# A change to a kernel

A Trainium2 kernel in Tile. Each change is traced through the code before it is run; then its result is given, and at the end why.

## The inputs

From the reference program:

~~~python
D_MODEL = 1024
BATCH = 1
SEQ = 2048
DEPTH = 1
GLA_HEADS = 4
GLA_DK = 64
GLA_DV = 128
GLA_QK_WIDTH = GLA_HEADS * GLA_DK
GLA_WIDTH = GLA_HEADS * GLA_DV
GATE_RANK = 16
GATE_NORMALIZER = 16.0
CHUNK = 64
CONV_WIDTH = D_MODEL // 2
CONV_GROUPS = 8
CONV_K = 3
MIX_WIDTH = GLA_WIDTH + CONV_WIDTH
D_FF = int(math.ceil(8 * D_MODEL / 3 / 256) * 256)
NORM_EPS = 1e-6
COL_Q = GLA_QK_WIDTH
COL_K = GLA_QK_WIDTH
COL_V = GLA_WIDTH
COL_G = GLA_WIDTH
COL_A = GATE_RANK
COL_CB = CONV_WIDTH
COL_CC = CONV_WIDTH
COL_CH = CONV_WIDTH
IN_COLS = COL_Q + COL_K + COL_V + COL_G + COL_A + COL_CB + COL_CC + COL_CH
kernel_name = "hymba_gla_shortconv_block"
_drawn_inputs = setup_inputs
def setup_inputs(seed: int = 0) -> dict:
    key = jax.random.key(seed)
    ks = jax.random.split(key, 16)
    f32 = jnp.float32
    n = lambda k, shape, scale: (jax.random.normal(k, shape, f32) * scale)
    return {
        "x": n(ks[0], (BATCH, SEQ, D_MODEL), 1.0),
        "norm1_g": 1.0 + n(ks[1], (DEPTH, D_MODEL), 0.02),
        "w_in": n(ks[2], (DEPTH, D_MODEL, IN_COLS), D_MODEL ** -0.5),
        "w_gate_up": n(ks[3], (DEPTH, GATE_RANK, GLA_QK_WIDTH), GATE_RANK ** -0.5),
        "b_gate": n(ks[4], (DEPTH, GLA_QK_WIDTH), 0.01),
        "gla_norm_g": 1.0 + n(ks[5], (DEPTH, GLA_DV), 0.02),
        "conv_w": n(ks[6], (DEPTH, CONV_K, CONV_WIDTH), CONV_K ** -0.5),
        "w_out": n(ks[7], (DEPTH, MIX_WIDTH, D_MODEL), MIX_WIDTH ** -0.5),
        "norm2_g": 1.0 + n(ks[8], (DEPTH, D_MODEL), 0.02),
        "w_ffn_gate": n(ks[9], (DEPTH, D_MODEL, D_FF), D_MODEL ** -0.5),
        "w_ffn_up": n(ks[10], (DEPTH, D_MODEL, D_FF), D_MODEL ** -0.5),
        "w_ffn_down": n(ks[11], (DEPTH, D_FF, D_MODEL), D_FF ** -0.5),
        "norm_f_g": 1.0 + n(ks[12], (D_MODEL,), 0.02),
    }
def setup_inputs(seed=0):
    import zlib
    import numpy as np
    out = dict(_drawn_inputs(seed))
    spreads = {}
    factors = {'b_gate': 8.0, 'gla_norm_g': 6.834, 'norm2_g': 4.98, 'norm_f_g': 2.887}
    for name, (base, spread) in spreads.items():
        noise = np.random.default_rng([zlib.crc32(name.encode()), seed]).standard_normal(out[name].shape)
        drawn = base * np.exp(spread * noise) if base else spread * noise
        out[name] = __import__('jax').numpy.asarray(drawn.astype(out[name].dtype))
    for name, factor in factors.items():
        out[name] = (out[name] * factor).astype(out[name].dtype)
    return out
~~~

## The kernel

This version passes the check below.

~~~python
from contextlib import ExitStack
from itertools import chain
import concourse.bass as bass
import concourse.tile as tile
from concourse import mybir
from concourse._compat import with_exitstack
from concourse.masks import make_identity
F32 = mybir.dt.float32
F32R = mybir.dt.float32r
U32 = mybir.dt.uint32
AF = mybir.ActivationFunctionType
ALU = mybir.AluOpType
PSUM = bass.MemoryType.PSUM
DRAM = bass.MemoryType.DRAM
P = 128
D = 1024
SEQ = 2048
PB = 512
NB = SEQ // PB
KD = D // P
PT = PB // P
HEADS = 4
DFF = 2816
NF = DFF // P
GROUPS = (0, 2, 5, 8)
LAST_GROUP = GROUPS[-1]
EPS = 1e-6
PRODUCTS = [
    ("A11", "B11"), ("S2", "T2"), ("S1", "T1"), ("S3", "T3"),
    ("A12", "B21"), ("A22", "T4"), ("S4", "B22"),
]
C_G1, C_G2, C_GF, C_BG, C_GN, C_CW = 0, 8, 16, 24, 26, 27
N_SMALL = 39
@with_exitstack
def tile_hymba_block(ctx, tc, x, xt, win, wa, wgu, wout, wffn, wdown, wdown_first, small, out):
    nc = tc.nc
    act, dve, pool, pe = nc.scalar, nc.vector, nc.gpsimd, nc.tensor
    def pool_of(name, bufs, **kw):
        return ctx.enter_context(tc.tile_pool(name=name, bufs=bufs, **kw))
    const = pool_of("const", 1)
    opp = pool_of("opp", 28)
    rawp = pool_of("rawp", 2)
    wqp = pool_of("wqp", 4)
    tp = pool_of("tp", 9)
    bx = pool_of("bx", 11)
    tiny = pool_of("tiny", 2)
    ps = pool_of("ps", 8, space=PSUM)
    dram = pool_of("dram", 1, space=DRAM)
    ident = const.tile([P, P], F32, name="ident")
    make_identity(nc, ident)
    ones = const.tile([P, P], F32, name="ones")
    dve.memset(ones[:], 1.0)
    mask = const.tile([P, 2, P], F32, name="mask")
    dve.memset(mask[:], 1.0)
    pool.affine_select(
        out=mask[:], in_=mask[:], compare_op=ALU.is_ge, fill=0.0, base=0,
        pattern=[[0, 2], [1, P]], channel_multiplier=-1,
    )
    one_t = ones[:, 0:1]
    sml = const.tile([P, N_SMALL], F32, name="sml")
    nc.sync.dma_start(sml[:], small)
    wgu_sb = const.tile([P, 256], F32, name="wgu_sb")
    wa_sb = const.tile([P, KD, 32], F32, name="wa_sb")
    scores = const.tile([P, HEADS, P], F32, name="scores")
    dve.memset(scores[:], 0.0)
    carry = const.tile([P, HEADS, P], F32, name="carry")
    dve.memset(carry[:], 0.0)
    state = [const.tile([P, P], F32, name=f"state{i}") for i in range(2)]
    halo = const.tile([P, 4, 2], F32, name="halo")
    dve.memset(halo[:], 0.0)
    def scratch(name, n):
        return [
            [dram.tile([P, PB], F32, name=f"{name}{b}_{i}") for i in range(n)] for b in range(NB)
        ]
    s_kq, s_d, s_v, s_g = scratch("sk", 4), scratch("sd", 2), scratch("sv", 4), scratch("sg", 4)
    s_mix, s_x1 = scratch("sm", 4), scratch("sx", KD)
    s_act = [
        [
            {
                n: dram.tile([P, PB], F32, name=f"sa{half}_{m}_{n}")
                for n in ("B11", "B12", "B21", "B22", "T1", "T2", "T3", "T4")
            }
            for m in range(NF // 2)
        ]
        for half in range(2)
    ]
    s_gla = [dram.tile([P, HEADS, PB], F32, name=f"sgla{b}") for b in range(NB)]
    s_rb = [dram.tile([P, PB], F32, name=f"srb{b}") for b in range(NB)]
    def col(c):
        return sml[:, c : c + 1]
    def bank(name="mm"):
        return ps.tile([P, PB], F32, name=name, tag="mm")
    def tt(name):
        return tp.tile([P, PB], F32, name=name, tag="t")
    def bt(name, shape=(P, PB)):
        return bx.tile(list(shape), F32, name=name, tag="b")
    def load(dst, src):
        return nc.sync.dma_start(dst, src)
    def store(dst, src):
        nc.scalar.dma_start(dst, src)
    last_hi, marks = [], [None]
    def split(src, hi, lo):
        last_hi[:] = [act.activation(hi, src, AF.Copy)]
        return dve.tensor_tensor(lo, src, hi.bitcast(F32), ALU.subtract)
    def rsqrt(y, v, l, y0):
        act.activation(l, v, AF.Ln)
        act.activation(y0, l, AF.Exp, scale=-0.5)
        dve.tensor_tensor(l, y0, y0, ALU.mult)
        dve.scalar_tensor_tensor(l, l, -0.5, v, ALU.mult, ALU.mult)
        dve.scalar_tensor_tensor(y, l, 1.5, y0, ALU.add, ALU.mult)
    def column_rstd(ssq, n):
        tot = bank("tot")
        pe.matmul(tot[:], ones[:], ssq[:], start=True, stop=True)
        finish_rstd(ssq, tot, n)
        return ssq
    def finish_rstd(v, tot, n):
        l, y0 = bt("l"), bt("y0")
        dve.tensor_scalar(v[:], tot[:], 1.0 / n, EPS, ALU.mult, ALU.add)
        rsqrt(v[:], v[:], l[:], y0[:])
    background = []
    pace = [0]
    def step():
        while background:
            try:
                next(background[0])
                return
            except StopIteration:
                background.pop(0)
    def tick():
        pace[0] += 1
        if pace[0] % 2 == 0:
            step()
    def drain_background(until=lambda: False):
        while background and not until():
            step()
    def split_op(src):
        o = opp.tile([P, 2, PB], F32R, name="op", tag="op")
        split(src, o[:, 0, :], o[:, 1, :])
        return o
    def no_operands():
        return {b: [] for _, b in PRODUCTS}
    def build(quad, ops, split_first=False):
        def put(n, src):
            ops[n].append(split_op(src[:]))
        def finish(k, t1, b12):
            b22 = quad(k + 4, 1)
            pool.tensor_tensor(t1[:], b22[:], t1[:], ALU.subtract)
            put("T2", t1)
            pool.tensor_tensor(b12[:], b22[:], b12[:], ALU.subtract)
            put("T3", b12)
            b21 = quad(k + 4, 0)
            put("B21", b21)
            pool.tensor_tensor(t1[:], t1[:], b21[:], ALU.subtract)
            put("T4", t1)
            put("B22", b22)
        if split_first:
            t1, b12 = [], []
            for k in range(4):
                t1.append(quad(k, 0))
                put("B11", t1[k])
            for k in range(4):
                b12.append(quad(k, 1))
                pool.tensor_tensor(t1[k][:], b12[k][:], t1[k][:], ALU.subtract)
                put("T1", t1[k])
            for k in range(4):
                finish(k, t1[k], b12[k])
            return
        for k in range(4):
            b11, b12 = quad(k, 0), quad(k, 1)
            t1 = bt("t1")
            put("B11", b11)
            pool.tensor_tensor(t1[:], b12[:], b11[:], ALU.subtract)
            put("T1", t1)
            finish(k, t1, b12)
    def build_first(quad, w, later):
        ops = {b: [] for _, b in PRODUCTS}
        h, o = {}, {}
        quarters = ("A11", "A12"), ("A21", "A22")
        los = []
        for j in range(2):
            for r in range(2):
                o[r, j] = bank()
            for k in range(KD):
                with ExitStack() as stack:
                    if len(los) > 1:
                        stack.enter_context(tc.issue_after(los[-2].ins))
                    h[k, j] = quad(k, j)
                x = opp.tile([P, 2, PB], F32R, name="op", tag="op")
                los.append(split(h[k, j][:], x[:, 0, :], x[:, 1, :]))
                if (j, k) == (0, 3):
                    rbs[1] = column_rstd(later, D)
                name = ("B11", "B12")[j] if k < 4 else ("B21", "B22")[j]
                ops.setdefault(name, []).append(x)
                c = slice(k % 4 * P, (k % 4 + 1) * P)
                for r in range(2):
                    q = w[quarters[r][k // 4]]
                    pe.matmul(o[r, j][:], q[:, 0, c], x[:, 0, :], start=k == 0, stop=False)
                    pe.matmul(o[r, j][:], q[:, 0, c], x[:, 1, :], start=False, stop=False)
                    pe.matmul(o[r, j][:], q[:, 1, c], x[:, 0, :], start=False, stop=k == KD - 1)
        for k in range(4):
            t1 = bt("t1")
            b11, b12, b21, b22 = h[k, 0], h[k, 1], h[k + 4, 0], h[k + 4, 1]
            for n, y, a, b in (
                ("T1", t1, b12, b11), ("T2", t1, b22, t1), ("T3", b12, b22, b12), ("T4", t1, t1, b21)
            ):
                pool.tensor_tensor(y[:], a[:], b[:], ALU.subtract)
                ops[n].append(split_op(y[:]))
        return ops, [(r, j, o[r, j], True) for j in range(2) for r in range(2)]
    def weight_quarter(src):
        n = src.shape[-1]
        h = wqp.tile([P, 2, PB], F32R, name="wq", tag="wq")[:, :, 0:n]
        split(src, h[:, 0, :], h[:, 1, :])
        return h
    def raw_weights(src):
        n = src.shape[-1]
        raw = rawp.tile([P, 4 * PB], F32, name="raw", tag="raw")[:, 0 : 4 * n]
        raw = raw.rearrange("p (a n) -> p a n", a=4)
        load(raw, src)
        return raw
    def unit_weights(src):
        raw = raw_weights(src)
        n = src.shape[-1]
        a11, a12, a22, a21 = [raw[:, i, :] for i in range(4)]
        s1 = rawp.tile([P, PB], F32, name="s1", tag="s1", bufs=1)[:, 0:n]
        w = {"A11": weight_quarter(a11)}
        pool.tensor_tensor(s1, a21, a22, ALU.add)
        pool.tensor_tensor(a21, a11, a21, ALU.subtract)
        pool.tensor_tensor(a11, s1, a11, ALU.subtract)
        w["S2"] = weight_quarter(a11)
        w["S1"] = weight_quarter(s1)
        w["S3"] = weight_quarter(a21)
        w["A12"] = weight_quarter(a12)
        w["A22"] = weight_quarter(a22)
        pool.tensor_tensor(a12, a12, a11, ALU.subtract)
        w["S4"] = weight_quarter(a12)
        return w
    def product_step(o, w, op, k, first):
        n = len(op)
        c = slice(k * P, (k + 1) * P)
        wh, wl = w[:, 0, c], w[:, 1, c]
        xh, xl = op[k][:, 0, :], op[k][:, 1, :]
        pe.matmul(o[:], wh, xh, start=first and k == 0, stop=False, skip_group_check=True)
        pe.matmul(o[:], wh, xl, start=False, stop=False, skip_group_check=True)
        return pe.matmul(o[:], wl, xh, start=False, stop=k == n - 1, skip_group_check=True)
    def unit(src, ops, wide=()):
        w = unit_weights(src)
        o = [None] * 7
        def mul(i, bank_of=None):
            if i in wide:
                return
            o[i] = bank() if bank_of is None else o[bank_of]
            n, m = PRODUCTS[i]
            for k in range(len(ops[m])):
                product_step(o[i], w[n], ops[m], k, bank_of is None)
            tick()
        for i in wide:
            o[i] = bank()
        for k in range(4 if wide else 0):
            for i in wide:
                n, m = PRODUCTS[i]
                product_step(o[i], w[n], ops[m], k, True)
            step()
        mul(0)
        p1 = tt("p1")
        act.activation(p1[:], o[0][:], AF.Copy)
        mul(1)
        u2 = tt("u2")
        marks.append(dve.tensor_tensor(u2[:], o[1][:], p1[:], ALU.add))
        mul(2)
        if wide:
            mul(3)
            dve.tensor_tensor(p1[:], u2[:], o[3][:], ALU.add)
        else:
            mul(3, 1)
            dve.tensor_tensor(p1[:], o[1][:], p1[:], ALU.add)
        c22 = tt("c22")
        dve.tensor_tensor(c22[:], o[2][:], p1[:], ALU.add)
        if wide:
            dve.tensor_tensor(u2[:], u2[:], o[2][:], ALU.add)
            mul(4)
            c11 = tt("c11")
            act.activation(c11[:], o[0][:], AF.Copy)
            dve.tensor_tensor(c11[:], o[4][:], c11[:], ALU.add)
        else:
            mul(4, 0)
            c11 = o[0]
        mul(5)
        dve.tensor_tensor(p1[:], p1[:], o[5][:], ALU.subtract)
        mul(6, None if wide else 2)
        dve.tensor_tensor(u2[:], u2[:], o[6 if wide else 2][:], ALU.add)
        return [(0, 0, c11, not wide), (1, 1, c22, False), (1, 0, p1, False), (0, 1, u2, False)]
    def settled(c, in_psum):
        if not in_psum:
            return c
        s = tt("c11")
        act.activation(s[:], c[:], AF.Copy)
        return s
    last_silu = []
    def silu(c, in_psum):
        s = tt("sg") if in_psum else c
        last_silu[:] = [act.activation(s[:], c[:], AF.Silu)]
        return s
    rbs = {}
    def row_stats(b):
        ssq = tiny.tile([P, PT, 2], F32, name="ssq", tag="ssq")
        for t in range(PT):
            for e in range(2):
                xn = bt("xn")
                r0 = b * PB + t * P
                load(xn[:], x[r0 : r0 + P, e * PB : (e + 1) * PB])
                act.activation(xn[:], xn[:], AF.Square, accum_out=ssq[:, t, e : e + 1])
            yield
        v, l, y0 = [tiny.tile([P, PT], F32, name=n, tag=n) for n in ("msq", "rl", "ry")]
        dve.tensor_tensor(v[:], ssq[:, :, 0], ssq[:, :, 1], ALU.add)
        dve.tensor_scalar(v[:], v[:], 1.0 / D, EPS, ALU.mult, ALU.add)
        rsqrt(v[:], v[:], l[:], y0[:])
        rb_ps = bank("rb_ps")
        for t in range(PT):
            rep = tiny.tile([P, P], F32, name="rep", tag="rep")
            dve.tensor_copy(rep[:], v[:, t : t + 1].to_broadcast([P, P]))
            pe.transpose(rb_ps[:, t * P : (t + 1) * P], rep[:], ident[:])
        rb = bt("rb2")
        act.activation(rb[:], rb_ps[:], AF.Copy)
        store(s_rb[b][:], rb[:])
    raws, first_weights, last_load = {}, {}, []
    def first_stats():
        for j in range(2):
            for k in range(KD):
                h = bt("h") if j else tt("h")
                raws[j, k] = h
                last_load[:] = [load(h[:], xt[j, :, k, :])]
            if j == 0:
                raw = raw_weights(win[0])
        ssq = [tiny.tile([P, PB], F32, name="rb2", tag="rb") for _ in range(2)]
        for j in range(2):
            for k in range(KD):
                if k == 0:
                    act.activation(ssq[j][:], raws[j, k][:], AF.Square)
                else:
                    q = opp.tile([P, 2, PB], F32, name="q", tag="op")
                    act.activation(q[:, 0, :], raws[j, k][:], AF.Square)
                    add = pool if j else dve
                    add.tensor_tensor(ssq[j][:], ssq[j][:], q[:, 0, :], ALU.add)
            if j == 0:
                rbs[0] = column_rstd(ssq[0], D)
                for n, i in (("A11", 0), ("A21", 3), ("A12", 1), ("A22", 2)):
                    first_weights[n] = weight_quarter(raw[:, i, :])
        return ssq[1]
    def scaled(src, g, rb, h=None):
        if h is None:
            h = bt("h")
            load(h[:], src)
        dve.scalar_tensor_tensor(h[:], h[:], g, rb[:], ALU.mult, ALU.mult)
        return h
    def build_h(half, later):
        a = [bank("a_ps") for _ in range(2)]
        for j in range(2):
            b = 2 * half + j
            if half:
                rbs[b] = tiny.tile([P, PB], F32, name="rb2", tag="rb")
                load(rbs[b][:], s_rb[b][:])
        def quad(k, j):
            h = scaled(
                xt[2 * half + j, :, k, :], col(C_G1 + k), rbs[2 * half + j],
                raws.get((2 * half + j, k)),
            )
            p0 = 32 * (k % 4)
            pe.matmul(
                a[j][p0 : p0 + 32, :], wa_sb[:, k, :], h[:], start=k < 4, stop=k >= 4,
                tile_position=(0, p0), skip_group_check=True,
            )
            return h
        first = None
        if half == 0:
            ops, first = build_first(quad, first_weights, later)
        else:
            ops = no_operands()
            build(quad, ops)
        a_sb = [bt("a_sb") for _ in range(2)]
        for j in range(2):
            act.activation(a_sb[j][:], a[j][:], AF.Copy)
            background.append(forget_gate(2 * half + j, a_sb[j]))
        return ops, first
    def forget_gate(b, a_sb):
        em, dn, el = [
            tiny.tile([P, 2, PT], F32, name=n, tag=n, bufs=4) for n in ("em", "dn", "el")
        ]
        for i in range(2):
            z = bank("z")
            pe.matmul(z[:], wgu_sb[:, i * P : (i + 1) * P], a_sb[:], start=True, stop=True)
            bg = col(C_BG + i)
            t1, t2 = bt("g1"), bt("g2")
            act.activation(t1[:], z[:], AF.Abs, bias=bg)
            dve.tensor_scalar(t2[:], z[:], bg, 0.0, ALU.add, ALU.min)
            act.activation(t1[:], t1[:], AF.Exp, scale=-1.0)
            act.activation(t1[:], t1[:], AF.Ln, bias=one_t)
            dve.tensor_tensor(t2[:], t2[:], t1[:], ALU.subtract)
            for t in range(PT):
                s = slice(t * P, (t + 1) * P)
                dve.tensor_tensor_scan(t1[:, s], ones[:], t2[:, s], 0.0, ALU.mult, ALU.add)
            bs = t1.rearrange("p (a b) -> p a b", b=P)
            dd = t2.rearrange("p (a b) -> p a b", b=P)
            act.activation(em[:, i, :], bs[:, :, 63], AF.Exp, scale=1.0 / 16.0)
            dve.tensor_tensor(dd, bs, bs[:, :, 63:64].to_broadcast([P, PT, P]), ALU.subtract)
            act.activation(el[:, i, :], dd[:, :, P - 1], AF.Exp, scale=1.0 / 16.0)
            dve.tensor_tensor(dn[:, i, :], em[:, i, :], el[:, i, :], ALU.mult)
            store(s_d[b][i][:], t2[:])
            yield
        decays[b] = em, dn, el
    def in_proj(half, ops, first):
        def units():
            for u in range(12):
                with ExitStack() as stack:
                    if half == 0 and u == 1:
                        stack.enter_context(tc.issue_after(last_load[0].ins))
                    yield first if u == 0 and first else unit(win[u], ops)
        units = units()
        for dst, i0 in ((s_kq, 0), (s_kq, 2), (s_v, 0), (s_v, 2)):
            for r, j, c, p in next(units):
                store(dst[2 * half + j][i0 + r][:], settled(c, p)[:])
        for i0 in (0, 2):
            for r, j, c, p in next(units):
                store(s_g[2 * half + j][i0 + r][:], silu(c, p)[:])
        background.append(gla_half(half))
        for i0 in (0, 2):
            cc = {(r, j): settled(c, p) for r, j, c, p in next(units)}
            ch = {(r, j): c for r, j, c, _ in next(units)}
            for r in range(2):
                i = i0 + r
                for j in range(2):
                    s = tp.tile([P, PB + 2], F32, name="u", tag="t")
                    dve.tensor_tensor(s[:, 2:], ch[r, j][:], cc[r, j][:], ALU.mult)
                    dve.tensor_copy(s[:, 0:2], halo[:, i, :])
                    dve.tensor_copy(halo[:, i, :], s[:, PB : PB + 2])
                    y = cc[r, j]
                    dve.tensor_scalar(y[:], s[:, 0:PB], col(C_CW + i), None, ALU.mult)
                    for n in (1, 2):
                        dve.scalar_tensor_tensor(
                            y[:], s[:, n : n + PB], col(C_CW + 4 * n + i), y[:], ALU.mult, ALU.add
                        )
            for r, j, c, _ in next(units):
                y = cc[r, j]
                dve.tensor_tensor(y[:], c[:], y[:], ALU.mult)
                store(s_mix[2 * half + j][i0 + r][:], y[:])
    def gla_half(half):
        chunks = [(b, t) for b in (2 * half, 2 * half + 1) for t in range(PT)]
        with tc.issue_after(last_silu[0].ins):
            tables = act.preload_act_table_set("natural_log_exp_and_others")
        with tc.issue_after(tables.ins):
            nxt = gla_load(*chunks[0])
        for n, (b, t) in enumerate(chunks):
            cur = nxt
            s = gla_scores(b, t, *cur)
            yield
            if n + 1 < len(chunks):
                nxt = gla_load(*chunks[n + 1])
            o = gla_outputs(b, t, *s)
            yield
            gla_finish(b, t, *o)
            done.add((b, t))
            yield
    decays = {}
    done = set()
    def gla_load(b, t):
        s = slice(t * P, (t + 1) * P)
        kq, e, vt, g = [bt(n, (P, 4, P)) for n in ("kq", "ee", "vt", "gt")]
        for dst, src in ((kq, s_kq[b]), (e[:, 2:4, :], s_d[b]), (vt, s_v[b]), (g, s_g[b])):
            for i, r in enumerate(src):
                load(dst[:, i, :], r[:, s])
        act.activation(e[:, 0:2, :], e[:, 2:4, :], AF.Exp, scale=-1.0 / 16.0)
        act.activation(e[:, 2:4, :], e[:, 2:4, :], AF.Exp, scale=1.0 / 16.0)
        dve.tensor_tensor(kq[:, 0:2, :], kq[:, 0:2, :], e[:, 0:2, :], ALU.mult)
        dve.scalar_tensor_tensor(
            kq[:, 2:4, :], kq[:, 2:4, :], 0.125, e[:, 2:4, :], ALU.mult, ALU.mult
        )
        return kq, e, vt, g
    def gla_scores(b, t, kq, kt, v, g):
        sc = [ps.tile([P, 2, P], F32, name="sc", tag="mm") for _ in range(2)]
        for i in range(2):
            for e in range(2):
                r = slice(64 * e, 64 * e + 64)
                pe.matmul(sc[e][:, i, :], kq[r, i, :], kq[r, 2 + i, :], start=True, stop=True)
        smv = scores.rearrange("p (i e) c -> p e i c", e=2)
        for e in range(2):
            dve.copy_predicated(smv[:, e], mask[:].bitcast(U32), sc[e][:])
        kt_ps = ps.tile([P, 2, P], F32, name="kt_ps", tag="mm")
        for i in range(2):
            pe.transpose(kt_ps[:, i, :], kq[:, i, :], ident[:])
        v_ps = ps.tile([P, HEADS, P], F32, name="v_ps", tag="mm")
        for h in range(HEADS):
            pe.transpose(v_ps[:, h, :], v[:, h, :], ident[:])
        act.activation(kt[:, 0:2, :], kt_ps[:], AF.Copy)
        act.activation(v[:], v_ps[:], AF.Copy)
        if b or t:
            em = decays[b][0]
            for h in range(HEADS):
                i, r = h // 2, slice(64 * (h % 2), 64 * (h % 2) + 64)
                act.activation(carry[r, h, :], state[i][r, :], AF.Copy, scale=em[r, i, t : t + 1])
        return kq, kt, v, g
    def gla_outputs(b, t, kq, kt, v, g):
        first = b == 0 and t == 0
        _, dn, el = decays[b]
        o = ps.tile([P, HEADS, P], F32, name="o_ps", tag="mm")
        for h in range(HEADS):
            pe.matmul(o[:, h, :], scores[:, h, :], v[:, h, :], start=True, stop=first)
            if not first:
                pe.matmul(o[:, h, :], kq[:, 2 + h // 2, :], carry[:, h, :], start=False, stop=True)
        if b < NB - 1 or t < PT - 1:
            kv = ps.tile([P, 2, P], F32, name="kv", tag="mm")
            for i in range(2):
                for e in range(2):
                    pe.matmul(
                        kv[64 * e : 64 * e + 64, i, :], kt[:, i, 64 * e : 64 * e + 64],
                        v[:, 2 * i + e, :], start=True, stop=True,
                    )
            for i in range(2):
                last = el[:, i, t : t + 1]
                if first:
                    dve.tensor_scalar(state[i][:], kv[:, i, :], last, None, ALU.mult)
                else:
                    kvs = tiny.tile([P, P], F32, name="kvs", tag="kvs")
                    dve.tensor_scalar(kvs[:], kv[:, i, :], last, None, ALU.mult)
                    dve.scalar_tensor_tensor(
                        state[i][:], state[i][:], dn[:, i, t : t + 1], kvs[:], ALU.mult, ALU.add
                    )
        ssq, l, y0 = [tiny.tile([P, HEADS], F32, name=n, tag=n) for n in ("hsq", "hl", "hy")]
        sq = tiny.tile([P, P], F32, name="sq", tag="rep")
        for h in range(HEADS):
            act.activation(sq[:], o[:, h, :], AF.Square, accum_out=ssq[:, h : h + 1])
        dve.tensor_scalar(ssq[:], ssq[:], 1.0 / P, EPS, ALU.mult, ALU.add)
        rsqrt(ssq[:], ssq[:], l[:], y0[:])
        osb = bt("osb", (P, HEADS, P))
        rs = ssq[:].rearrange("p (h c) -> p h c", c=1).to_broadcast([P, HEADS, P])
        dve.tensor_tensor(osb[:], o[:], rs, ALU.mult)
        return osb, g
    def gla_finish(b, t, osb, g):
        ot = ps.tile([P, HEADS, P], F32, name="ot", tag="mm")
        for h in range(HEADS):
            pe.transpose(ot[:, h, :], osb[:, h, :], ident[:])
        dve.scalar_tensor_tensor(osb[:], ot[:], col(C_GN), g[:], ALU.mult, ALU.mult)
        store(s_gla[b][:, :, t * P : (t + 1) * P], osb[:])
    def plain_weights(src, n):
        raw = rawp.tile([P, 4, PB], F32, name="raw", tag="raw")
        load(raw[:, 0:n, :], src)
        for i in range(n):
            h = weight_quarter(raw[:, i, :])
            for k in range(4):
                yield h[:, 0, k * P : (k + 1) * P], h[:, 1, k * P : (k + 1) * P]
    def sum_squares(ssq, y, first):
        if first:
            act.activation(ssq[:], y, AF.Square)
        else:
            q = tt("q")
            act.activation(q[:], y, AF.Square)
            pool.tensor_tensor(ssq[:], ssq[:], q[:], ALU.add)
    def build_mix(half):
        ops = []
        for k in range(KD):
            pair = []
            for j in range(2):
                b = 2 * half + j
                m = bt("m")
                load(m[:], s_gla[b][:, k, :] if k < HEADS else s_mix[b][k - HEADS][:])
                pair.append(split_op(m[:]))
            ops.append(pair)
        return ops
    def rb_later(ssq, b):
        for _ in range(4):
            yield
        rb = column_rstd(ssq, D)
        store(s_rb[b][:], rb[:])
        yield
    def out_proj(half, ops):
        ssq = [tiny.tile([P, PB], F32, name=f"ssx{j}", tag=f"ssx{j}", bufs=1) for j in range(2)]
        ws = chain.from_iterable(plain_weights(wout[u], 4) for u in range(4))
        for d0 in range(0, KD, 2):
            o = {(e, j): bank() for e in range(2) for j in range(2)}
            for k in range(KD):
                for e in range(2):
                    wh, wl = next(ws)
                    for j in range(2):
                        m = ops[k][j]
                        pe.matmul(o[e, j][:], wh, m[:, 0, :], start=k == 0, stop=False)
                        pe.matmul(o[e, j][:], wh, m[:, 1, :], start=False, stop=False)
                    for j in range(2):
                        pe.matmul(
                            o[e, j][:], wl, ops[k][j][:, 0, :], start=False, stop=k == KD - 1
                        )
                tick()
            for e in range(2):
                for j in range(2):
                    b, dt = 2 * half + j, d0 + e
                    y = tt("y")
                    load(y[:], xt[b, :, dt, :])
                    dve.tensor_tensor(y[:], y[:], o[e, j][:], ALU.add)
                    store(s_x1[b][dt][:], y[:])
                    sum_squares(ssq[j], y[:], dt == 0)
        for j in range(2):
            background.append(rb_later(ssq[j], 2 * half + j))
    def build_h2(half):
        rb = []
        for j in range(2):
            r = tiny.tile([P, PB], F32, name="rb2", tag="rb")
            load(r[:], s_rb[2 * half + j][:])
            rb.append(r)
        ops, before = no_operands(), marks[-3]
        def quad(k, j):
            with ExitStack() as stack:
                if before is not None:
                    stack.enter_context(tc.issue_after(before.ins))
                return scaled(s_x1[2 * half + j][k][:], col(C_G2 + k), rb[j])
        build(quad, ops, True)
        return ops
    def ffn_up(half, ops):
        for m in range(NF // 2):
            us = unit(wffn[2 * m], ops, range(7) if m == 0 else ())
            sg = {(r, j): silu(c, p) for r, j, c, p in us}
            for r, j, c, _ in unit(wffn[2 * m + 1], ops):
                s = sg[r, j]
                dve.tensor_tensor(s[:], c[:], s[:], ALU.mult)
            b11, b12, b21, b22 = [sg[r, j] for r in range(2) for j in range(2)]
            t1, t2, t3, t4 = [bt(n) for n in ("t1", "t2", "t3", "t4")]
            dst = s_act[half][m]
            for n, y in (("B11", b11), ("B21", b21), ("B22", b22), ("B12", b12)):
                if n != "B12" or half == 1 and m >= LAST_GROUP:
                    store(dst[n][:], y[:])
            for y, p, q in ((t1, b12, b11), (t2, b22, t1), (t3, b22, b12), (t4, t2, b21)):
                pool.tensor_tensor(y[:], p[:], q[:], ALU.subtract)
            background.insert(0, store_later(dst, zip(("T1", "T2", "T3", "T4"), (t1, t2, t3, t4))))
    def store_later(dst, values):
        for n, y in values:
            yield
            with tc.issue_after(last_hi[0].ins):
                store(dst[n][:], y[:])
    def act_op(half, m, n):
        a = bt("av")
        load(a[:], s_act[half][m][n][:])
        return split_op(a[:])
    def ffn_down(half):
        y = {}
        for u, m0 in enumerate(GROUPS):
            ms = range(m0, m0 + (3 if u else 2))
            last = m0 == LAST_GROUP
            if last:
                drain_background()
            ops = {n: [act_op(half, m, n) for m in ms] for _, n in PRODUCTS}
            if u == 0:
                for d in range(KD):
                    pair = opp.tile([P, 2, PB], F32, name="y", tag="op") if d < KD - 1 else None
                    for j in range(2):
                        y[d, j] = bt("y")[:] if pair is None else pair[:, j, :]
                        load(y[d, j], s_x1[2 * half + j][d][:])
            if last and half:
                ssq = [
                    tiny.tile([P, PB], F32, name=f"ssx{j}", tag=f"ssx{j}", bufs=1) for j in range(2)
                ]
            for d0 in range(0, KD, 2):
                src = wdown[4 * u - 4 + d0 // 2] if u else wdown_first[d0 // 2]
                if last and half and d0 == KD - 2:
                    last_unit(src, ops, [act_op(half, m, "B12") for m in ms], y, ssq)
                    break
                for r, j, c, p in unit(src, ops):
                    yy = y[d0 + r, j]
                    eng = dve if p or last and half and r != j else pool
                    eng.tensor_tensor(yy, c[:], yy, ALU.add)
                    if last and half:
                        sum_squares(ssq[j], yy, d0 == 0 and r == j)
                    elif last:
                        store(s_x1[2 * half + j][d0 + r][:], yy)
        if half == 0:
            background.append(finish_later(half))
    def finish_later(half):
        for j in range(2):
            ssq = tiny.tile([P, PB], F32, name="ssx0", tag="ssx0", bufs=1)
            for d in range(KD):
                y = bt("y")
                load(y[:], s_x1[2 * half + j][d][:])
                yield
                sum_squares(ssq, y[:], d == 0)
            yield
            rb = column_rstd(ssq, D)
            for d in range(KD):
                y = bt("y")
                load(y[:], s_x1[2 * half + j][d][:])
                yield
                dve.scalar_tensor_tensor(y[:], y[:], col(C_GF + d), rb[:], ALU.mult, ALU.mult)
                store(out[2 * half + j, :, d, :], y[:])
    def last_unit(src, ops, b12, y, ssq):
        raw = raw_weights(src)
        w = [weight_quarter(raw[:, i, :]) for i in (0, 1, 3, 2)]
        columns = (ops["B11"], ops["B21"]), (b12, ops["B22"])
        with tc.issue_after(last_hi[0].ins):
            act.preload_act_table_set("natural_log_exp_and_others")
        def norm(j, qs):
            tot = bank("tot")
            for i, q in enumerate(qs):
                pe.matmul(tot[:], ones[:], q[:], start=i == 0, stop=i == len(qs) - 1)
            finish_rstd(qs[0], tot, D)
        def scale(j, rb):
            for d in range(KD):
                yy = y[d, j]
                if d % 3 == 1:
                    act.activation(yy, yy, AF.Copy, scale=col(C_GF + d))
                    pool.tensor_tensor(yy, yy, rb[:], ALU.mult)
                else:
                    dve.scalar_tensor_tensor(
                        yy, yy, col(C_GF + d), rb[:], ALU.mult, ALU.mult
                    )
                load(out[2 + j, :, d, :], yy)
        qs = [ssq[:1], ssq[1:]]
        for j in range(2):
            for r in range(2):
                o = bank()
                with ExitStack() as stack:
                    if j or r:
                        stack.enter_context(tc.issue_after(done.ins))
                    for i in range(2):
                        for k in range(len(b12)):
                            done = product_step(o, w[2 * r + i], columns[j][i], k, i == 0)
                yy = y[KD - 2 + r, j]
                dve.tensor_tensor(yy, o[:], yy, ALU.add)
                q = tt("q")
                act.activation(q[:], yy, AF.Square)
                qs[j].append(q)
                if j and not r:
                    norm(0, qs[0])
        norm(1, qs[1])
        for j in range(2):
            scale(j, qs[j][0])
    act.preload_act_table_set("natural_log_exp_and_others")
    later = first_stats()
    load(wa_sb[:], wa)
    load(wgu_sb[:], wgu)
    for half in range(2):
        ops, first = build_h(half, later)
        if half == 0:
            background.extend([row_stats(2), row_stats(3)])
        in_proj(half, ops, first)
    for half in range(2):
        drain_background(lambda: (2 * half + 1, PT - 1) in done)
        out_proj(half, build_mix(half))
    for half in range(2):
        ffn_up(half, build_h2(half))
        ffn_down(half)
    drain_background()
_INS = ["x", "xt", "win", "wa", "wgu", "wout", "wffn", "wdown", "wdown_first", "small"]
_OUTS = [((NB, P, KD, PB), "float32")]
def _layout(i):
    import numpy as np
    c = np.ascontiguousarray
    x = np.asarray(i["x"])[0]
    w = np.asarray(i["w_in"])[0]
    q, k, v, g, a = 0, 256, 512, 1024, 1536
    cb, cc, ch = 1552, 2064, 2576
    def tiles(m, c0):
        return m[:, c0 : c0 + P].reshape(-1, P, P)
    def unit(m, c0, c1):
        t0, t1 = tiles(m, c0), tiles(m, c1)
        quads = [t0[:4], t0[4:], t1[4:], t1[:4]]
        return np.stack(quads).transpose(2, 0, 1, 3).reshape(P, 4, PB)
    win = [unit(w, s, s + P) for s in (k, q, v, v + 256, g, g + 256)]
    for i0 in (0, 256):
        win += [unit(w, s + i0, s + i0 + P) for s in (cc, ch, cb)]
    wa = np.zeros((P, KD, 32), w.dtype)
    wa[:, :, :16] = w[:, a : a + 16].reshape(KD, P, 16).transpose(1, 0, 2)
    wgu = np.zeros((4, 32, 256), w.dtype)
    wgu[:, :16] = np.asarray(i["w_gate_up"])[0]
    wg, wu = np.asarray(i["w_ffn_gate"])[0], np.asarray(i["w_ffn_up"])[0]
    ff = []
    for m in range(NF // 2):
        ff += [unit(s, 2 * m * P, (2 * m + 1) * P) for s in (wg, wu)]
    def stream(m, n, group):
        t = np.stack([tiles(m, d * P) for d in range(KD)])
        t = t.reshape(KD // group, group, -1, P, P).transpose(0, 2, 1, 3, 4).reshape(n, 16, P, P)
        return t.transpose(0, 2, 1, 3).reshape(n, P, 4, PB)
    wd = np.asarray(i["w_ffn_down"])[0]
    def down(m0, n):
        us = []
        for d0 in range(0, KD, 2):
            t0, t1 = [tiles(wd, (d0 + e) * P)[2 * m0 : 2 * (m0 + n)] for e in range(2)]
            us.append(np.stack([t0[0::2], t0[1::2], t1[1::2], t1[0::2]]))
        return np.stack(us).transpose(0, 3, 1, 2, 4).reshape(-1, P, 4, n * P)
    small = np.concatenate(
        [
            np.asarray(i["norm1_g"])[0].reshape(8, P),
            np.asarray(i["norm2_g"])[0].reshape(8, P),
            np.asarray(i["norm_f_g"]).reshape(8, P),
            np.asarray(i["b_gate"])[0].reshape(2, P),
            np.asarray(i["gla_norm_g"])[0].reshape(1, P),
            np.asarray(i["conv_w"])[0].reshape(12, P),
        ]
    ).T
    return {
        "x": c(x),
        "xt": c(x.reshape(NB, PB, KD, P).transpose(0, 3, 2, 1)),
        "win": c(np.stack(win)),
        "wa": wa,
        "wgu": wgu.reshape(P, 256),
        "wout": c(stream(np.asarray(i["w_out"])[0], 4, 2)),
        "wffn": c(np.stack(ff)),
        "wdown": c(np.concatenate([down(m0, 3) for m0 in (2, 5, 8)])),
        "wdown_first": c(down(0, 2)),
        "small": c(small),
    }
def kernel(**inputs):
    import numpy as _np
    import concourse.bacc as _bacc
    import concourse.tile as _tile
    from concourse import mybir as _mybir
    from concourse.bass_utils import run_bass_kernel_spmd as _run
    nc = _bacc.Bacc("TRN2", target_bir_lowering=False, num_devices=1)
    given = _layout(inputs)
    arrays, args = {}, []
    for name in _INS:
        a = given[name]
        arrays[f"in_{name}_dram"] = a
        args.append(
            nc.dram_tensor(
                f"in_{name}_dram", a.shape, _mybir.dt.from_np(a.dtype), kind="ExternalInput"
            ).ap()
        )
    for i, (shape, dtype) in enumerate(_OUTS):
        dt = _mybir.dt.from_np(_np.dtype(dtype))
        args.append(nc.dram_tensor(f"out_{i}_dram", shape, dt, kind="ExternalOutput").ap())
    with _tile.TileContext(nc, schedule_with_timeline_sim=True) as tc:
        tile_hymba_block(tc, *args)
    r = _run(nc, [arrays], core_ids=[0])
    o = r.results[0]["out_0_dram"]
    return o.transpose(0, 3, 2, 1).reshape(1, SEQ, D)
~~~

## The check

Each version is built for the chip and then run in the instruction-level simulator with its race detector on. The run must end, and the outputs must be finite and agree with the reference within bounds. A version can fail by a data race, a semaphore race, a deadlock, NaN or inf, wrong values, a read of memory that it has not written, or a refusal by the build. The simulator fills memory that was never written with NaN and refuses most reads of bytes that still belong to an earlier tile. Tile gives a tile its slot at its first write; tiles of one tag take their slots in the order in which the code first writes them, while other ready work may be reordered; a deadlock over slots is found when the kernel is built. The race detector takes semaphore waits and drains, with what follows from them, as order. Queue order serves between TensorE's matmuls and transposes, except in the row-tile case below; on another engine it does not order a compute instruction's write after an earlier compute instruction's read, whatever the distance. It also counts as data races, when nothing orders them, two engines on one PSUM bank and 32-partition quadrant, reads included; two matmuls from different row tiles of one tiling mode into one bank and quadrant; and two Pool instructions in which different Q7 cores both read or both write the same 16 partitions, the cores being counted from each operand's start partition. A wait on an engine's compute instruction covers its earlier compute instructions. Most reads of SBUF or PSUM bytes last written under another tensor's name are refused, padding included.

## Change 1, to the kernel above

~~~diff
--- before.py
+++ after.py
@@ -42,15 +42,18 @@
     rawp = pool_of("rawp", 2)
     wqp = pool_of("wqp", 4)
     tp = pool_of("tp", 9)
-    bx = pool_of("bx", 11)
     tiny = pool_of("tiny", 2)
     ps = pool_of("ps", 8, space=PSUM)
     dram = pool_of("dram", 1, space=DRAM)
-    ident = const.tile([P, P], F32, name="ident")
+    mixing = ExitStack()
+    mixer = mixing.enter_context(tc.tile_pool(name="mixer", bufs=1))
+    mtiny = mixing.enter_context(tc.tile_pool(name="mtiny", bufs=2))
+    bx = [mixing.enter_context(tc.tile_pool(name="bx", bufs=11)), None]
+    ident = mixer.tile([P, P], F32, name="ident")
     make_identity(nc, ident)
     ones = const.tile([P, P], F32, name="ones")
     dve.memset(ones[:], 1.0)
-    mask = const.tile([P, 2, P], F32, name="mask")
+    mask = mixer.tile([P, 2, P], F32, name="mask")
     dve.memset(mask[:], 1.0)
     pool.affine_select(
         out=mask[:], in_=mask[:], compare_op=ALU.is_ge, fill=0.0, base=0,
@@ -59,14 +62,14 @@
     one_t = ones[:, 0:1]
     sml = const.tile([P, N_SMALL], F32, name="sml")
     nc.sync.dma_start(sml[:], small)
-    wgu_sb = const.tile([P, 256], F32, name="wgu_sb")
-    wa_sb = const.tile([P, KD, 32], F32, name="wa_sb")
-    scores = const.tile([P, HEADS, P], F32, name="scores")
+    wgu_sb = mixer.tile([P, 256], F32, name="wgu_sb")
+    wa_sb = mixer.tile([P, KD, 32], F32, name="wa_sb")
+    scores = mixer.tile([P, HEADS, P], F32, name="scores")
     dve.memset(scores[:], 0.0)
-    carry = const.tile([P, HEADS, P], F32, name="carry")
+    carry = mixer.tile([P, HEADS, P], F32, name="carry")
     dve.memset(carry[:], 0.0)
-    state = [const.tile([P, P], F32, name=f"state{i}") for i in range(2)]
-    halo = const.tile([P, 4, 2], F32, name="halo")
+    state = [mixer.tile([P, P], F32, name=f"state{i}") for i in range(2)]
+    halo = mixer.tile([P, 4, 2], F32, name="halo")
     dve.memset(halo[:], 0.0)
     def scratch(name, n):
         return [
@@ -77,7 +80,7 @@
     s_act = [
         [
             {
-                n: dram.tile([P, PB], F32, name=f"sa{half}_{m}_{n}")
+                n: dram.tile([P, 2, PB], F32, name=f"sa{half}_{m}_{n}")
                 for n in ("B11", "B12", "B21", "B22", "T1", "T2", "T3", "T4")
             }
             for m in range(NF // 2)
@@ -93,7 +96,7 @@
     def tt(name):
         return tp.tile([P, PB], F32, name=name, tag="t")
     def bt(name, shape=(P, PB)):
-        return bx.tile(list(shape), F32, name=name, tag="b")
+        return bx[0].tile(list(shape), F32, name=name, tag="b")
     def load(dst, src):
         return nc.sync.dma_start(dst, src)
     def store(dst, src):
@@ -302,7 +305,7 @@
         return s
     rbs = {}
     def row_stats(b):
-        ssq = tiny.tile([P, PT, 2], F32, name="ssq", tag="ssq")
+        ssq = mtiny.tile([P, PT, 2], F32, name="ssq", tag="ssq")
         for t in range(PT):
             for e in range(2):
                 xn = bt("xn")
@@ -310,13 +313,13 @@
                 load(xn[:], x[r0 : r0 + P, e * PB : (e + 1) * PB])
                 act.activation(xn[:], xn[:], AF.Square, accum_out=ssq[:, t, e : e + 1])
             yield
-        v, l, y0 = [tiny.tile([P, PT], F32, name=n, tag=n) for n in ("msq", "rl", "ry")]
+        v, l, y0 = [mtiny.tile([P, PT], F32, name=n, tag=n) for n in ("msq", "rl", "ry")]
         dve.tensor_tensor(v[:], ssq[:, :, 0], ssq[:, :, 1], ALU.add)
         dve.tensor_scalar(v[:], v[:], 1.0 / D, EPS, ALU.mult, ALU.add)
         rsqrt(v[:], v[:], l[:], y0[:])
         rb_ps = bank("rb_ps")
         for t in range(PT):
-            rep = tiny.tile([P, P], F32, name="rep", tag="rep")
+            rep = mtiny.tile([P, P], F32, name="rep", tag="rep")
             dve.tensor_copy(rep[:], v[:, t : t + 1].to_broadcast([P, P]))
             pe.transpose(rb_ps[:, t * P : (t + 1) * P], rep[:], ident[:])
         rb = bt("rb2")
@@ -383,7 +386,7 @@
         return ops, first
     def forget_gate(b, a_sb):
         em, dn, el = [
-            tiny.tile([P, 2, PT], F32, name=n, tag=n, bufs=4) for n in ("em", "dn", "el")
+            mtiny.tile([P, 2, PT], F32, name=n, tag=n, bufs=4) for n in ("em", "dn", "el")
         ]
         for i in range(2):
             z = bank("z")
@@ -518,13 +521,13 @@
                 if first:
                     dve.tensor_scalar(state[i][:], kv[:, i, :], last, None, ALU.mult)
                 else:
-                    kvs = tiny.tile([P, P], F32, name="kvs", tag="kvs")
+                    kvs = mtiny.tile([P, P], F32, name="kvs", tag="kvs")
                     dve.tensor_scalar(kvs[:], kv[:, i, :], last, None, ALU.mult)
                     dve.scalar_tensor_tensor(
                         state[i][:], state[i][:], dn[:, i, t : t + 1], kvs[:], ALU.mult, ALU.add
                     )
-        ssq, l, y0 = [tiny.tile([P, HEADS], F32, name=n, tag=n) for n in ("hsq", "hl", "hy")]
-        sq = tiny.tile([P, P], F32, name="sq", tag="rep")
+        ssq, l, y0 = [mtiny.tile([P, HEADS], F32, name=n, tag=n) for n in ("hsq", "hl", "hy")]
+        sq = mtiny.tile([P, P], F32, name="sq", tag="rep")
         for h in range(HEADS):
             act.activation(sq[:], o[:, h, :], AF.Square, accum_out=ssq[:, h : h + 1])
         dve.tensor_scalar(ssq[:], ssq[:], 1.0 / P, EPS, ALU.mult, ALU.add)
@@ -620,22 +623,23 @@
                 dve.tensor_tensor(s[:], c[:], s[:], ALU.mult)
             b11, b12, b21, b22 = [sg[r, j] for r in range(2) for j in range(2)]
             t1, t2, t3, t4 = [bt(n) for n in ("t1", "t2", "t3", "t4")]
-            dst = s_act[half][m]
-            for n, y in (("B11", b11), ("B21", b21), ("B22", b22), ("B12", b12)):
-                if n != "B12" or half == 1 and m >= LAST_GROUP:
-                    store(dst[n][:], y[:])
             for y, p, q in ((t1, b12, b11), (t2, b22, t1), (t3, b22, b12), (t4, t2, b21)):
                 pool.tensor_tensor(y[:], p[:], q[:], ALU.subtract)
-            background.insert(0, store_later(dst, zip(("T1", "T2", "T3", "T4"), (t1, t2, t3, t4))))
-    def store_later(dst, values):
+            values = [("B11", b11), ("B21", b21), ("B22", b22)]
+            if half == 1 and m >= LAST_GROUP:
+                values.append(("B12", b12))
+            values += [("T1", t1), ("T2", t2), ("T3", t3), ("T4", t4)]
+            background.insert(0, split_later(s_act[half][m], values))
+    def split_later(dst, values):
         for n, y in values:
             yield
-            with tc.issue_after(last_hi[0].ins):
-                store(dst[n][:], y[:])
+            o = bx[1].tile([P, 2, PB], F32R, name="so", tag="so")
+            split(y[:], o[:, 0, :], o[:, 1, :])
+            store(dst[n][:], o[:].bitcast(F32))
     def act_op(half, m, n):
-        a = bt("av")
-        load(a[:], s_act[half][m][n][:])
-        return split_op(a[:])
+        o = opp.tile([P, 2, PB], F32R, name="op", tag="op")
+        load(o[:].bitcast(F32), s_act[half][m][n][:])
+        return o
     def ffn_down(half):
         y = {}
         for u, m0 in enumerate(GROUPS):
@@ -739,6 +743,11 @@
     for half in range(2):
         drain_background(lambda: (2 * half + 1, PT - 1) in done)
         out_proj(half, build_mix(half))
+    mixing.close()
+    bx[:] = [
+        ctx.enter_context(tc.tile_pool(name=n, bufs=bufs, reuse_waits="tile"))
+        for n, bufs in (("fx", 7), ("fo", 5))
+    ]
     for half in range(2):
         ffn_up(half, build_h2(half))
         ffn_down(half)
~~~

### Trace

1. The diff, in order.
   - Pools: `bx` (11 slots) moves into `mixing` beside new pools `mixer` and `mtiny`. `ident` and `mask` go to `mixer`.
   - `wgu_sb`, `wa_sb`, `scores`, `carry`, `state` and `halo` go to `mixer`.
   - `s_act` DRAM tiles grow from `[P, PB]` to `[P, 2, PB]`.
   - `bt` draws from `bx[0]`, whichever pool that is when called.
   - `row_stats`, `forget_gate` and the GLA small tiles move from `tiny` to `mtiny`.
   - `ffn_up` does its four subtractions first and queues `split_later` with 7 values (8 for half 1, m >= 8), in place of immediate stores plus `store_later` with 4.
   - `act_op` loads a split pair straight into an `op` tile.
   - After `out_proj(1)`, `mixing.close()` runs. Then `bx[:]` becomes `fx` (7 slots) and `fo` (5 slots), with `reuse_waits="tile"`.

2. Space, first phase. const, `ones` 512 + `sml` padded 160 = 672. `mixer`: 512+1024+1024+1024+2048+2048+1024+32 = 8736. opp 28*4096 = 114688. rawp 16384+2048 = 18432. wqp 16384. tp 9*2080 = 18720. `tiny` keeps rb 4096 and ssx 4096 = 8192. `mtiny`: ssq 64, msq/rl/ry 192, rep 1024, kvs 1024, em/dn/el 384, hsq/hl/hy 192 = 2880. bx 22528. The total is 211232 bytes, the same as before the change.

3. Space, second phase. Persistent: 672+114688+18432+16384+18720+8192 = 177088. `fx` 7*2048 = 14336 and `fo` 5*4096 = 20480 bring it to 211904. The Trainium skill's SBUF page gives about 208 KiB usable, so about 1,000 bytes remain. Space closes.

4. Does anything still use a closed pool after `mixing.close()`? `gla_half(1)` has already ended when `out_proj(1)` starts: the fourth step of `out_proj(0)` ends it. `out_proj(1)` ticks 32 times, so it makes 16 steps. The two `rb_later` generators of half 0 yield 5 times each, so 10 steps finish both bodies, and `s_rb[0]` and `s_rb[1]` are stored before `build_h2(0)`. The two of half 1 remain. They hold `ssq` from `tiny` and call `bt("l")`, `bt("y0")` later, which reach `fx`. FFN code uses `ones` and `sml`, both in `const`, and never `ident` or `mask`. No use of a closed pool appears.

5. Are the new `so` and `op` tiles written in full before they are read? `split(y[:], o[:, 0, :], o[:, 1, :])` writes both halves, on ACT and DVE, from SBUF. `store(dst[n][:], o[:].bitcast(F32))` reads 2*PB words and fills a DRAM tile of the same shape. `load(o[:].bitcast(F32), ...)` has F32 on both sides, so nothing is cast. B12 is written only for half 1, m >= 8, and read only by `last_unit` for those m. The reads of the `so` and `op` tiles in SBUF are covered.

6. What does `fx` with 7 slots mean for `build_h2`? It calls `build(quad, ops, True)`. Each `quad` is `scaled(...)` with `h=None`, hence one `bt("h")` in tag "b". First loop, k = 0..3: `t1.append(quad(k, 0))`, so tiles 1 to 4 are held, since each `t1[k]` is read and rewritten later. Second loop: `b12.append(quad(k, 1))`. Trips k = 0, 1, 2 take tiles 5, 6, 7. Trip k = 3 asks for tile 8 for `b12[3]`.

7. Can any of the seven be free by then? The last use of `t1[0]` is the T4 split in `finish(0, ...)`; the last use of `b12[0]` is the T3 split there. The first line of `finish` is `b22 = quad(k + 4, 1)`, another tile of tag "b", and `t1 = b22 - t1` depends on it. Tiles of one tag are first written in code order, so `b22` for k = 0 is written after `b12[3]`. `b12[3]` needs a release from `t1[0..3]` or `b12[0..2]`. Each release needs a `finish`, which needs a tile queued behind `b12[3]`.

8. Could reordering of other ready work break this? The T1 subtractions and splits can run but release nothing, because `finish` still reads `t1[k]`. The `h` writes are loads from `s_x1`, whose own order changes nothing. The old pool had 11 slots: 8 held, plus `b22` and `b21` made 10 in `finish(0)`. Seven slots cannot hold the 8 that the loops keep live. The cycle holds on every schedule and belongs to half 0, before any FFN product.

9. Could older "b" tiles or the per-tile reuse option matter? Older ones are in the closed pool and only delay the first writes. `reuse_waits="tile"` is not explained by the printed lines; by its name it concerns waits on reused bytes, and it adds no slot. The cycle stands without it.

10. `split_later` pacing in `ffn_up`. Two units tick 14 times per m, so 7 steps. The generator yields once before each of its 7 values and needs 8 `next` calls to emit all of them. After m = 1's units, T4 of m = 0 is still pending. Then `background.insert(0, ...)` puts m = 1's generator in front. Each later m leaves another `t4` tile held in `fx`, and `t1..t4` of the next m need four more slots. This passes 7 within the loop, long before `drain_background()` in `ffn_down`. The old generator had 4 values, 5 calls, and finished each time. This is a second slot cycle, reached later.

11. Other places. In `ffn_down`, 7 operand lists of 3 plus 7 `y` pairs are 28 `op` tiles, equal to the pool, as before. `y[7, j]` takes two `fx` slots, and `act_op` no longer takes any. The three "so" uses at a time are each released by their store, so `fo` has no cycle of its own.

12. Ranking. The cycle in `build_h2(0)` is certain on every schedule: eight live tiles in a tag with seven slots. It is met when the kernel is built, before anything is simulated. The `t4` accumulation is of the same kind and comes later. Space closes with about 1,000 bytes left, and no race or stale read was found that could be met first. The forecast is a slot deadlock found by the build.

Verdict before the run: it deadlocks (chance of passing: 3 in 100).

### Result

The version deadlocked.

~~~text
DeadlockException: Deadlock detected!
Tile h_7062 (needed by I-7063, InstDMACopy from kernel.py::101) is waiting for a slot of tag 'b' of pool 'fx' (bufs=7); all of that tag's slots are held by h_7017, h_7023, h_7029, h_7035, h_7041, h_7048, h_7055.
Tile raw_7449 (needed by I-7450, InstDMACopy from kernel.py::101) is waiting for a slot of tag 'raw' (without tag= or offset=, a tile's tag is its name) of pool 'rawp' (bufs=2); all of that tag's slots are held by raw_7165, raw_7301.
Tile wq_7186 (needed by I-7187, InstActivation from kernel.py::106) is waiting for a slot of tag 'wq' (without tag= or offset=, a tile's tag is its name) of pool 'wqp' (bufs=4); all of that tag's slots are held by wq_7174, wq_7177, wq_7180, wq_7183.
If the tiles on a line above must be live at the same time, raise bufs= for their tag or give some of them another tag.
  line 834, in kernel: with _tile.TileContext(nc, schedule_with_timeline_sim=True) as tc:
~~~

## Trying a fix

Steps 6 and 7 found it: h_7062 is the eighth tag 'b' tile and the seven named holders fill `fx` (bufs=7); the `raw` and `wq` waits likely follow from it. `build` needs ten. Step 10's pending `t4` is mended too, by yielding after each value.

~~~diff
--- before.py
+++ after.py
@@ -633,8 +633,8 @@
     def split_later(dst, values):
         for n, y in values:
-            yield
             o = bx[1].tile([P, 2, PB], F32R, name="so", tag="so")
             split(y[:], o[:, 0, :], o[:, 1, :])
             store(dst[n][:], o[:].bitcast(F32))
+            yield
     def act_op(half, m, n):
         o = opp.tile([P, 2, PB], F32R, name="op", tag="op")
@@ -747,5 +747,5 @@
     bx[:] = [
         ctx.enter_context(tc.tile_pool(name=n, bufs=bufs, reuse_waits="tile"))
-        for n, bufs in (("fx", 7), ("fo", 5))
+        for n, bufs in (("fx", 11), ("fo", 3))
     ]
     for half in range(2):
~~~

Ten live tiles fit in 11 slots, and 11*2048 + 3*4096 is again 34816 bytes, so the total stays 211904. Seven steps per m now emit all seven values; the eight-value generators of half 1 leave at most two `t4` tiles, which fit. Each `so` tile is freed by its own store. The F32 load into an F32R operand tile and the reuse of the closed pools' bytes remain untested. Chance of passing: 80 in 100.

The patched version passed the check.

The run confirms that the patched version builds and agrees with the reference; it was not run on a chip. The patch cures the fault and gives up two `fo` slots. "`build` needs ten" and "Ten live tiles" are false: nine suffice, since `b21` can take the slot that `b12[0]` leaves after the T3 split. No run tested the moved `yield` alone, so it is not proven.

## Why change 1 failed

The check's own text gives the deciding rules: tiles of one tag are first written in code order, and a deadlock over slots is found when the kernel is built. Before the change the same loops drew on `bx` with 11 slots, two more than the nine that `finish(0, ...)` needs.

On a chip. The build stops while the instructions are being ordered, so no program exists and nothing reaches a chip.

The trace in hindsight. The forecast was right, and steps 6 and 7 decided it.

Three side remarks are false. Step 8 counts 10 tiles held in `finish(0)`; by step 7's own account `b12[0]` ends at the T3 split, before `b21`, so 9 slots are enough. Step 11 says "The three "so" uses at a time"; `split_later` asks for one "so" tile per value, seven or eight per m. Step 10 says that two units tick 14 times per m; for m = 0 the wide unit returns from each `mul` before `tick()` and calls `step()` four times itself, so only the second unit's 7 ticks count. No `split_later` generator is queued at that point, so step 10's count for the later m stands.

Step 9 left `reuse_waits="tile"` open; the result shows that it added no slot. Step 10's second cycle was not reached by a run. One `t4` left per m gives 4 + 4 = 8 tiles at m = 4, but there the new `t4` can still take the slot of `t1` after its split. At m = 6 six held `t4` tiles plus `t1` and `t2`, which must be live together, need 8 slots, and that is a cycle. The patched version lacks it, because `yield` now follows the store, so 7 steps emit 7 values. For half 1, m >= 8, with 8 values, a `t4` still lags, which 11 slots hold.

To carry over. When a change splits or shrinks a shared tile pool, count for every caller of the tag how many of its tiles must be live at once, each from its first write to its last use, with the first writes in code order; here `build` with `split_first` keeps eight live, and nine inside `finish`.
